# A change to a kernel

A Trainium2 kernel in Tile for eight cores. Each change is traced through the code before it is run; then its result is given, and at the end why.

## The inputs

From the reference program:

~~~python
D_MODEL = 1024
BATCH = 1
SEQ = 512
DEPTH = 1
GRID_W = 64
CTX_LEN = 256
EPS = 1e-6
N_MOD = 6
SGU_WIDTH = 1024
SGU_CHUNK = 128
SGU_GROUPS = 8
SGU_GROUP_DIM = SGU_WIDTH // SGU_GROUPS
GLA_HEADS = 4
GLA_KEY_DIM = D_MODEL // 2
GLA_VAL_DIM = D_MODEL
GLA_HEAD_K = GLA_KEY_DIM // GLA_HEADS
GLA_HEAD_V = GLA_VAL_DIM // GLA_HEADS
GLA_RANK = 16
GLA_GATE_NORMALIZER = 16.0
GLA_CHUNK = 64
D_FF = 2816
CONV_K = 3
IN_SPLITS = (SGU_WIDTH, SGU_WIDTH, GLA_KEY_DIM, GLA_VAL_DIM, D_MODEL, D_MODEL, GLA_KEY_DIM, GLA_VAL_DIM, 2 * GLA_RANK)
D_IN = sum(IN_SPLITS)
OFF_KVG = sum(IN_SPLITS[:6])
kernel_name = "hybrid_sgu_gla_convglu_prefix_dit"
_drawn_inputs = setup_float32
def setup_float32(seed: int = 0) -> dict:
    key = jax.random.key(0)
    ks = jax.random.split(key, 32)
    def nrm(k, shape, scale):
        return jax.random.normal(k, shape, jnp.float32) * scale
    def gain(k, shape):
        return 1.0 + nrm(k, shape, 0.1)
    D = D_MODEL
    return {
        "x": nrm(ks[0], (BATCH, SEQ, D), 1.0),
        "c": nrm(ks[1], (BATCH, D), 1.0),
        "ctx": nrm(ks[2], (BATCH, CTX_LEN, D), 1.0),
        "c_ctx": nrm(ks[3], (D,), 1.0),
        "w_ada": nrm(ks[4], (DEPTH, D, N_MOD * D), 0.5 * D ** -0.5),
        "b_ada": nrm(ks[5], (DEPTH, N_MOD * D), 0.01),
        "norm1_g": gain(ks[6], (DEPTH, D)),
        "norm2_g": gain(ks[7], (DEPTH, D)),
        "w_in": nrm(ks[8], (DEPTH, D, D_IN), D ** -0.5),
        "sgu_ln_g": gain(ks[9], (DEPTH, SGU_WIDTH)),
        "sgu_ln_b": nrm(ks[10], (DEPTH, SGU_WIDTH), 0.01),
        "sgu_w": nrm(ks[11], (DEPTH, SGU_GROUPS, SGU_CHUNK, SGU_CHUNK), 0.5 * SGU_CHUNK ** -0.5),
        "sgu_b": gain(ks[12], (DEPTH, SGU_GROUPS, SGU_CHUNK)),
        "gla_w2": nrm(ks[13], (DEPTH, 2, GLA_RANK, GLA_KEY_DIM), GLA_RANK ** -0.5),
        "gla_b2": nrm(ks[14], (DEPTH, 2, GLA_KEY_DIM), 0.1),
        "gla_norm_g": gain(ks[15], (DEPTH, GLA_VAL_DIM)),
        "w_br_a": nrm(ks[16], (DEPTH, SGU_WIDTH, D), SGU_WIDTH ** -0.5),
        "w_br_b": nrm(ks[17], (DEPTH, GLA_VAL_DIM, D), GLA_VAL_DIM ** -0.5),
        "w_o": nrm(ks[18], (DEPTH, D, D), D ** -0.5),
        "ffn_w_up": nrm(ks[19], (DEPTH, D, 2 * D_FF), D ** -0.5),
        "ffn_conv_w": nrm(ks[20], (DEPTH, CONV_K, CONV_K, D_FF), 1.0 / CONV_K),
        "ffn_conv_b": nrm(ks[21], (DEPTH, D_FF), 0.01),
        "ffn_w_down": nrm(ks[22], (DEPTH, D_FF, D), D_FF ** -0.5),
        "final_norm_g": gain(ks[23], (D,)),
    }
def setup_float32(seed=0):
    import zlib
    import numpy as np
    out = dict(_drawn_inputs(seed))
    spreads = {}
    factors = {'ctx': 4.032,
     'c_ctx': 6.136,
     'b_ada': 5.034,
     'sgu_ln_g': 8.0,
     'sgu_ln_b': 64.0,
     'sgu_b': 4.652,
     'gla_w2': 2.708,
     'gla_b2': 8.0,
     'gla_norm_g': 5.028,
     'ffn_conv_b': 31.983}
    for name, (base, spread) in spreads.items():
        noise = np.random.default_rng([zlib.crc32(name.encode()), seed]).standard_normal(out[name].shape)
        drawn = base * np.exp(spread * noise) if base else spread * noise
        out[name] = __import__('jax').numpy.asarray(drawn.astype(out[name].dtype))
    for name, factor in factors.items():
        out[name] = (out[name] * factor).astype(out[name].dtype)
    return out
def setup_inputs():
    return {k: jnp.asarray(v).astype(jnp.bfloat16) for k, v in setup_float32(0).items()}
~~~

## The kernel

This version passes the check below.

~~~python
from contextlib import ExitStack
from concourse import mybir
import concourse.bass as bass
from concourse.libnrt import PhysicalAddress, physical_to_logical_core_id
from concourse.replica_groups import get_dma_mask_from_physical
BF = mybir.dt.bfloat16
F32 = mybir.dt.float32
I32 = mybir.dt.int32
AF = mybir.ActivationFunctionType
OP = mybir.AluOpType
AX = mybir.AxisListType
ET = mybir.EngineType
RG = [list(range(8))]
C8 = ("core_a", "core_b", "hbm")
EPS = 1e-6
NV = 5
ALIAS = dict(tp0="vz0", tp1="vz1", tp2="gsd", pl0="osd", pl1="grv", th="hr0", gw="hr1", ca1="xs", ca2="xr", x1="junk", oall0="wbb", oall1="wba", oall2="hc", oall3="w_u", h2r3="hc", h2r2="w_vs", h2r1="w_k", ca0="w_q", h2r0="hT", ysd0="kT", ysd1="St", yrv0="wv", yrv1="hr1",
             x2="w_q", ge0="w_u", ge1="uT", x2q="hr0", x2w="kd", ysd2="wg", yrv2="Eb", yrv3="Ei", ysd3="Ec")
def input_shard_spec():
    return {
        "x": (None, C8, None),
        "c": (None, C8),
        "ctx": (None, C8, None),
        "c_ctx": (C8,),
        "w_ada": (None, C8, None),
        "sgu_ln_g": (None, C8),
        "sgu_ln_b": (None, C8),
        "sgu_w": (None, C8, None, None),
        "sgu_b": (None, C8, None),
        "gla_w2": (None, "hbm", None, ("core_a", "core_b")),
        "gla_b2": (None, "hbm", ("core_a", "core_b")),
        "ffn_conv_w": (None, None, None, C8),
        "ffn_conv_b": (None, C8),
        "ffn_w_down": (None, C8, None),
    }
def kernel(tc, ins, outs):
    nc = tc.nc
    V, S, G, T = nc.vector, nc.scalar, nc.gpsimd, nc.tensor
    pid = nc.partition_id(engines=[ET.SP, ET.DVE])
    x, ctx = ins["x"], ins["ctx"]
    SYNC = mybir.DependencyInfo(mybir.DependencyClass.Sync, mybir.DependencyReason.DATA)
    with tc.sbuf_pool(name="sb", bufs=1) as sb, ExitStack() as es:
        es.enter_context(tc.manual_schedule(engines={ET.PE, ET.DVE, ET.Activation, ET.Pool}))
        pst = es.enter_context(ExitStack())
        pp = [pst.enter_context(tc.psum_pool(name="psA", bufs=4))]
        psv = pst.enter_context(ExitStack())
        pV = psv.enter_context(tc.psum_pool(name="psV", bufs=4))
        def psum(name, shape=(128, 512), dt=F32):
            return pp[0].tile(list(shape), dt, name=name, tag="ps")
        def t_(name, shape, dt=BF):
            return sb.tile(list(shape), dt, name=name, tag=ALIAS.get(name, name))
        class Exchange:
            def __init__(self, items):
                self.items = items
                self.cm = tc.collective(replica_groups=RG, shared_outs=[r for r, _, _ in items], sems=len(items))
                self.cc = self.cm.__enter__()
                self.sems, self.incs = list(self.cc.sems), []
            def send(self):
                r, s, k = self.items[len(self.incs)]
                pat = dict(rearrange="R P S F -> S P R F") if k == "a2a" else dict(repeat="R p f -> S p R f")
                self.incs.append(self.cc.remote_dma_broadcast_einops(r, s, remote_sem=self.sems[len(self.incs)], **pat))
            def close(self):
                while len(self.incs) < len(self.items):
                    self.send()
                for (r, _, _), m, i in zip(self.items, self.sems, self.incs):
                    self.cc.wait_inc(m, i, acquire=[r])
                self.cm.__exit__(None, None, None)
        def xch(items):
            Exchange(items).close()
        def newton(name, src, scale, shape, fill=lambda i: None):
            xx, y, t, w = [t_(f"{name}_{q}", shape, F32) for q in "xytw"]
            V.tensor_scalar(out=xx[:], in0=src, scalar1=scale, scalar2=EPS, op0=OP.mult, op1=OP.add)
            V.tensor_scalar(out=y[:].bitcast(I32), in0=xx[:].bitcast(I32), scalar1=-0.5, scalar2=1597463007.0, op0=OP.mult, op1=OP.add)
            fill(1)
            V.tensor_tensor(out=t[:], in0=y[:], in1=y[:], op=OP.mult)
            fill(2)
            V.tensor_tensor(out=w[:], in0=t[:], in1=xx[:], op=OP.mult)
            V.tensor_scalar(out=t[:], in0=w[:], scalar1=0.375, scalar2=-1.25, op0=OP.mult, op1=OP.add)
            V.tensor_tensor(out=w[:], in0=t[:], in1=w[:], op=OP.mult)
            V.scalar_tensor_tensor(out=y[:], in0=w[:], scalar=1.875, in1=y[:], op0=OP.add, op1=OP.mult)
            return y
        def rsqrt(name, src, n, shape, more=None):
            xx, y = t_(f"{name}_x", shape, F32), t_(f"{name}_y", shape, F32)
            V.tensor_scalar(out=xx[:], in0=src, scalar1=n * EPS, scalar2=more, op0=OP.add, **({} if more is None else dict(op1=OP.add)))
            G.tensor_tensor(out=y[:], in0=xx[:], in1=mhalf[0:shape[0], 0:shape[1]], op=OP.pow)
            return y
        lds = []
        def ld(out, in_, w=4, after=None):
            i = nc.sync.dma_start(out=out, in_=in_)
            if after is not None:
                tc.add_manual_dep(i.ins, after.ins.name, SYNC, reason="behind the row exchange")
            if w and len(lds) >= w:
                tc.add_manual_dep(i.ins, lds[-w].ins.name, SYNC, reason="load window")
            lds.append(i)
        xr = t_("xr", [96, 1024])
        cc2 = t_("cc2", [128, 2])
        vr = t_("vr", [56, 128])
        dum = t_("dum", [128, 1], F32)
        V.memset(dum[:], 0.0)
        mhalf = t_("mhalf", [128, 64], F32)
        V.memset(mhalf[:], -0.5)
        epsc = t_("epsc", [128, 1], F32)
        V.memset(epsc[:], EPS)
        ld(xr[0:64, :], x[0])
        nc.scalar.dma_start(out=xr[64:96, :], in_=ctx[0])
        S.activation(dum[:], dum[:], AF.Tanh)
        nc.sync.dma_start(out=cc2[:, 0:1], in_=ins["c"].rearrange("o p -> p o"))
        nc.gpsimd.dma_start(out=cc2[:, 1:2], in_=ins["c_ctx"].rearrange("(p o) -> p o", o=1))
        wada = t_("wada", [128, 6144])
        ld(wada[:, 0:2048], ins["w_ada"][0][:, 0:2048], 0)
        win = ins["w_in"][0].rearrange("(k p) n -> p k n", p=128)
        wv = t_("wv", [128, 8, 272])
        ld(wv[:, :, 256:272], win[:, :, bass.ds((pid % 2) * 16 + 7168, 16)], 0)
        for h in range(2):
            ld(wv[:, 4 * h:4 * h + 4, 0:256], win[:, 4 * h:4 * h + 4, bass.ds((pid // 2) * 256 + 6144, 256)], 0)
        wk, wq, wu, wvs = [t_("w_" + n, [128, 8, 128]) for n in ("k", "q", "u", "vs")]
        h128 = (pid // 2) * 128
        w2 = t_("w2", [17, 128])
        nc.gpsimd.dma_start(out=vr[0:48, :], in_=ins["b_ada"].rearrange("o (r p) -> (o r) p", p=128))
        nc.gpsimd.dma_start(out=vr[48:56, :], in_=ins["norm1_g"].rearrange("o (r p) -> (o r) p", p=128))
        wg = t_("wg", [128, 8, 384])
        ident, ones, BD = [t_(n, [128, 128]) for n in ("ident", "ones", "BD")]
        mU, mL, mSU, mSL = [t_(n, [128, 128]) for n in ("mU", "mL", "mSU", "mSL")]
        V.memset(ones[:], 1.0)
        for m, op, c in ((ident, OP.is_equal, -1), (mU, OP.is_ge, 1), (mL, OP.is_ge, -1), (mSU, OP.is_gt, 1), (mSL, OP.is_gt, -1)):
            G.affine_select(out=m[:], in_=ones[:], pattern=[[c, 128]], compare_op=op, fill=0.0, base=0, channel_multiplier=-c)
        wu_zero = t_("wu_zero", [128, 512])
        V.memset(wu_zero[:], 0.0)
        fl8 = t_("fl8", [128, 8], F32)
        fl = t_("fl", [128, 2], F32)
        V.memset(fl8[:, 0::2], 0.0)
        V.memset(fl8[:, 1::2], 1.0)
        V.memset(BD[:], 0.0)
        V.memset(BD[0:64, 0:64], 1.0)
        V.memset(BD[64:128, 64:128], 1.0)
        gcol = t_("gcol", [128, 48], F32)
        V.memset(gcol[:, 8:32], 0.0)
        V.memset(gcol[:, 32:48], 0.5)
        V.tensor_copy(out=fl[:, 0:1], in_=fl8[:, bass.ds(pid, 1)])
        V.tensor_scalar(out=fl[:, 1:2], in0=fl[:, 0:1], scalar1=-1.0, scalar2=1.0, op0=OP.mult, op1=OP.add)
        vz = [t_(f"vz{i}", [128, 4, 256]) for i in range(2)]
        lrT = t_("lrT", [17, 6, 128])
        apad = [t_(f"apad{j}", [128, 10, 66]) for j in range(3)]
        TC = t_("TC", [128, 2, 128])
        tmp = t_("tmp", [128, 128])
        mc = t_("mc", [128, 2, 256])
        def blend(out, a, b):
            V.tensor_tensor(out=tmp[:], in0=b[:], in1=a[:], op=OP.subtract)
            V.scalar_tensor_tensor(out=out, in0=tmp[:], scalar=fl[:, 0:1], in1=a[:], op0=OP.mult, op1=OP.add)
        mS = t_("mS", [128, 1, 64])
        def masks():
            blend(TC[:, 0, :], mU, mL)
            V.tensor_tensor(out=TC[:, 0, :], in0=TC[:, 0, :], in1=BD[:], op=OP.mult)
            V.tensor_tensor(out=TC[:, 1, :], in0=BD[:], in1=TC[:, 0, :], op=OP.subtract)
        def masks_c():
            blend(mc[:, 0, 0:128], mSL, mSU)
            V.tensor_copy(out=mc[:, 1, 128:256], in_=mc[:, 0, 0:128])
            V.tensor_scalar(out=mc[:, 0, 128:256], in0=ones[:], scalar1=fl[:, 0:1], scalar2=None, op0=OP.mult)
            V.tensor_scalar(out=mc[:, 1, 0:128], in0=ones[:], scalar1=fl[:, 1:2], scalar2=None, op0=OP.mult)
            for h in (0, 64):
                V.tensor_copy(out=mS[h:h + 64, 0, :], in_=TC[h:h + 64, 0, h:h + 64])
        def warm(name, lhsT, n):
            p = psum(name)
            for _ in range(n):
                T.matmul(p[:], lhsT=lhsT, rhs=wu_zero[:], start=True, stop=True)
        warm("warm0", ones[:], 9)
        junk = t_("junk", [128, 1024])
        ss1 = t_("ss1", [96, 1], F32)
        ss2 = t_("ss2", [96, 1], F32)
        S.activation(junk[0:96, 0:512], xr[:, 0:512], AF.Square, accum_out=ss1[:])
        V.scalar_tensor_tensor(out=junk[0:96, 512:1024], in0=xr[:, 512:1024], scalar=1.0, in1=xr[:, 512:1024], op0=OP.mult, op1=OP.mult, accum_out=ss2[:])
        sc_e = t_("sc_e", [128, 2], F32)
        S.activation(sc_e[:], cc2[:], AF.Tanh, scale=0.5)
        ad1 = t_("ad1", [128, 32], F32)
        ad1r = t_("ad1r", [128, 8, 32], F32)
        hs = [t_(f"hs{h}", [128, 2, 192]) for h in range(2)]
        hr = [t_(f"hr{h}", [128, 8, 192]) for h in range(4)]
        X1 = Exchange([(ad1r[:], ad1[:], "ag")] + [(hr[i][:], hs[i // 2][:, i % 2, :], "ag") for i in range(4)])
        rv = rsqrt("rv", ss1[:], 1024, [96, 1], ss2[:])
        V.tensor_scalar(out=sc_e[:], in0=sc_e[:], scalar1=0.5, scalar2=0.5, op0=OP.mult, op1=OP.add)
        scb = t_("scb", [128, 2])
        V.tensor_tensor(out=scb[:], in0=sc_e[:], in1=cc2[:], op=OP.mult)
        ad_p = psum("ad_p", [128, 16, 2])
        for j in range(16):
            T.matmul(ad_p[:, j, :], lhsT=wada[:, j * 128:(j + 1) * 128], rhs=scb[:], start=True, stop=True)
        xs = t_("xs", [96, 1024])
        xs_p = [psum(f"xs_p{h}", [128, 4, 64], BF) for h in range(2)]
        xc_p = [pV.tile([128, 4, 32], BF, name=f"xc_p{h}", tag="pv") for h in range(2)]
        for h in range(2):
            V.tensor_scalar(out=xs[:, h * 512:h * 512 + 512], in0=xr[:, h * 512:h * 512 + 512], scalar1=rv[:], scalar2=32.0, op0=OP.mult, op1=OP.mult)
            if h == 1:
                V.tensor_copy(out=ad1[:], in_=ad_p[:].rearrange("p a b -> p (a b)"))
            for k in range(4):
                T.transpose(xs_p[h][:, k, :], xs[0:64, (4 * h + k) * 128:(4 * h + k + 1) * 128], ident[0:64, 0:64])
            for k in range(4):
                T.transpose(xc_p[h][:, k, :], xs[64:96, (4 * h + k) * 128:(4 * h + k + 1) * 128], ident[64:96, 64:96])
        for h in range(2):
            V.tensor_copy(out=hs[h][:, :, 0:128].rearrange("p a (k c) -> p a k c", k=2), in_=xs_p[h][:].rearrange("p (a k) c -> p a k c", a=2))
            hcopy = S.copy(out=hs[h][:, :, 128:192].rearrange("p a (k c) -> p a k c", k=2), in_=xc_p[h][:].rearrange("p (a k) c -> p a k c", a=2))
        X1.close()
        G.memset(vz[0][64:128], 0.0)
        G.memset(vz[1][0:64], 0.0)
        nc.gpsimd.dma_start(out=w2[0:16, :], in_=ins["gla_w2"][0, 0])
        nc.gpsimd.dma_start(out=w2[16:17, :], in_=ins["gla_b2"][0])
        vr2 = t_("vr2", [26, 128])
        nc.gpsimd.dma_start(out=vr2[0:8, :], in_=ins["norm2_g"].rearrange("o (r p) -> (o r) p", p=128))
        nc.gpsimd.dma_start(out=vr2[8:16, :], in_=ins["final_norm_g"].rearrange("(r p) -> r p", p=128))
        nc.gpsimd.dma_start(out=vr2[16:24, :], in_=ins["gla_norm_g"].rearrange("o (r p) -> (o r) p", p=128))
        nc.gpsimd.dma_start(out=vr2[24:25, :], in_=ins["sgu_ln_g"][:, :])
        nc.gpsimd.dma_start(out=vr2[25:26, :], in_=ins["sgu_ln_b"][:, :])
        sw = t_("sw", [128, 128])
        nc.gpsimd.dma_start(out=sw[:], in_=ins["sgu_w"][0, 0])
        bB = t_("bB", [128, 128])
        nc.gpsimd.dma_start(out=bB[:], in_=ins["sgu_ln_b"][0].partition_broadcast(128))
        bsB = t_("bsB", [128, 128])
        nc.gpsimd.dma_start(out=bsB[:], in_=ins["sgu_b"][0, 0].partition_broadcast(128))
        cwr = t_("cwr", [10, 352])
        nc.gpsimd.dma_start(out=cwr[0:9, :], in_=ins["ffn_conv_w"][0].rearrange("a b c -> (a b) c"))
        nc.gpsimd.dma_start(out=cwr[9:10, :], in_=ins["ffn_conv_b"][:, :])
        for wt, base in ((wk, 5632), (wq, 2048), (wvs, 1024), (wu, 0)):
            off = (h128 if base in (2048, 5632) else pid * 128) + base
            for h in range(2):
                ld(wt[:, 4 * h:4 * h + 4], win[:, 4 * h:4 * h + 4, bass.ds(off, 128)], 3, hcopy)
        for k in range(0, 8, 2):
            ld(wg[:, k:k + 2], win[:, k:k + 2, bass.ds(pid * 384 + 2560, 384)])
        for h in range(4):
            ld(wada[:, 2048 + 1024 * h:3072 + 1024 * h], ins["w_ada"][0][:, 2048 + 1024 * h:3072 + 1024 * h])
        wba, wbb, wo = [t_(n, [128, 8, 1024]) for n in ("wba", "wbb", "wo")]
        wos = ins["w_o"][0].rearrange("(k p) n -> p k n", p=128)
        for wt, nm in ((wba, "w_br_a"), (wbb, "w_br_b")):
            src = ins[nm][0].rearrange("(k p) n -> p k n", p=128)
            for k in range(8):
                ld(wt[:, k], src[:, k])
        for k in range(4):
            ld(wo[:, k], wos[:, k])
        wup = t_("wup", [128, 8, 704])
        wdn = t_("wdn", [128, 3, 1024])
        def late_loads(after):
            for k in range(4, 8):
                ld(wo[:, k], wos[:, k], 3, after)
            wus = ins["ffn_w_up"][0].rearrange("(k p) n -> p k n", p=128)
            p352 = pid * 352
            for k in range(0, 8, 2):
                for a in range(2):
                    ld(wup[:, k:k + 2, 352 * a:352 * a + 352], wus[:, k:k + 2, bass.ds(p352 + 2816 * a, 352)])
        v1_p = psum("v1_p", [128, 56], BF)
        T.transpose(v1_p[:], vr[0:56, :], ident[0:56, 0:56])
        vT = t_("vT", [128, 82], F32)
        V.tensor_copy(out=vT[:, 0:56], in_=v1_p[:])
        bada, n1g, n2g, fng = vT[:, 0:48], vT[:, 48:56], vT[:, 56:64], vT[:, 64:72]
        glg, sgg = vT[:, 72:80], vT[:, 80:81]
        warm("warm1", hs[1][:, 0, 0:128], 7)
        m1 = t_("m1", [128, 16, 2], F32)
        V.tensor_reduce(out=m1[:].rearrange("p a b -> p (a b)"), in_=ad1r[:].rearrange("p r f -> p f r"), axis=AX.X, op=OP.add)
        V.tensor_tensor(out=m1[:], in0=m1[:], in1=bada[:, 0:16].unsqueeze(2).to_broadcast([128, 16, 2]), op=OP.add)
        gs = t_("gs", [128, 8, 2], F32)
        V.scalar_tensor_tensor(out=gs[:], in0=m1[:, 8:16, :], scalar=1.0, in1=n1g.unsqueeze(2).to_broadcast([128, 8, 2]), op0=OP.add, op1=OP.mult)
        hT = t_("hT", [128, 8, 8, 64])
        hc = t_("hc", [128, 8, 8, 32])
        for k in range(8):
            src = hr[k // 2]
            j = k % 2
            V.tensor_scalar(out=hT[:, k], in0=src[:, :, j * 64:j * 64 + 64], scalar1=gs[:, k, 0:1], scalar2=m1[:, k, 0:1], op0=OP.mult, op1=OP.add)
            S.activation(hc[:, k], src[:, :, 128 + j * 32:160 + j * 32], AF.Identity, scale=gs[:, k, 1:2], bias=m1[:, k, 1:2])
        V.memset(lrT[:], 1.0)
        for j in range(3):
            V.memset(apad[j][:], 0.0)
        hTf = hT[:].rearrange("p k r c -> p k (r c)")
        hcf = hc[:].rearrange("p k r c -> p k (r c)")
        def rows(t, k):
            return hTf[:, k, t * 128:(t + 1) * 128] if t < 4 else hcf[:, k, (t - 4) * 128:(t - 3) * 128]
        def projT(name, w, rhs, n):
            p = psum(name)
            for k in range(8):
                T.matmul(p[:, 0:n], lhsT=w[:, k, :], rhs=rhs[:, k, :], start=(k == 0), stop=(k == 7))
            return p
        vcx = t_("vcx", [128, 2, 256])
        lr = t_("lr", [128, 6, 16])
        bigp = lambda name, shape: pV.tile(shape, F32, name=name, tag="pv")
        v_p = [bigp(f"v_p{t}", [128, 272])[:] for t in range(4)] + [psum(f"v_p{t}", [128, 272])[:] for t in (4, 5)]
        def val(t, ks):
            for k in ks:
                T.matmul(v_p[t], lhsT=rows(t, k), rhs=wv[:, k, :], start=(k == 0), stop=(k == 7))
        for k in range(7):
            for t in range(4):
                val(t, (k,))
        for t in range(4):
            val(t, (7,))
            V.tensor_copy(out=lr[:, t, :], in_=v_p[t][:, 256:272])
        for t in range(4):
            for i in range(2):
                V.tensor_copy(out=vz[i][64 * i:64 * i + 64, t, :], in_=v_p[t][64 * i:64 * i + 64, 0:256])
        for t in range(4, 6):
            val(t, range(8))
            S.copy(out=lr[:, t, :], in_=v_p[t][:, 256:272])
            S.copy(out=vcx[:, t - 4, :], in_=v_p[t][:, 0:256])
        masks()
        kT = t_("kT", [128, 8, 64])
        kTf = kT[:].rearrange("p n c -> p (n c)")
        kc = t_("kc", [128, 256])
        sp = t_("sp", [128, 6, 128])
        def lr_t(ts):
            p = psum(f"lr_p{ts[0]}", [16, len(ts), 128], BF)
            for i, t in enumerate(ts):
                T.transpose(p[:, i, :], lr[:, t, :], ident[:])
            S.copy(out=lrT[0:16, ts[0]:ts[-1] + 1, :], in_=p[:])
        def decay(ts):
            p = psum(f"z_p{ts[0]}", [128, len(ts), 128])
            for i, t in enumerate(ts):
                T.matmul(p[:, i, :], lhsT=lrT[:, t, :], rhs=w2[:], start=True, stop=True)
            S.activation(sp[:, ts[0]:ts[-1] + 1, :], p[:], AF.Softplus, scale=-1.0)
        lr_t(range(4))
        p = projT("k_p", wk, hTf, 512)
        V.tensor_copy(out=kTf, in_=p[:])
        lr_t(range(4, 6))
        decay(range(4))
        masks_c()
        p = projT("kc_p", wk, hcf, 256)
        V.tensor_copy(out=kc[:], in_=p[:, 0:256])
        decay(range(4, 6))
        mi_p = psum("mi_p", [128, 184], BF)
        v2_p, cw_p, swT_p = mi_p[:, 0:26], mi_p[:, 26:56].rearrange("p (j q) -> p j q", j=3), mi_p[:, 56:184]
        T.transpose(v2_p, vr2[:], ident[0:26, 0:26])
        cw = t_("cw", [128, 3, 10], F32)
        for j in range(3):
            n = 128 if j < 2 else 96
            T.transpose(cw_p[0:n, j, :], cwr[:, j * 128:j * 128 + n], ident[0:10, 0:10])
        T.transpose(swT_p, sw[:], ident[:])
        q_p, d_p = bigp("q_p", [128, 512])[:], bigp("d_p", [128, 264])
        b_p, c_p = bigp("b_p", [128, 4, 128]), bigp("c_p", [128, 4, 128])
        for t in range(4):
            T.matmul(c_p[:, t, :], lhsT=sp[:, t, :], rhs=TC[:, 1, :], start=True, stop=True)
        for t in range(4):
            T.matmul(b_p[:, t, :], lhsT=sp[:, t, :], rhs=TC[:, 0, :], start=True, stop=True)
        for t in range(2):
            T.matmul(d_p[:, 8:264], lhsT=sp[:, 4 + t, :], rhs=mc[:, t, :], start=(t == 0), stop=(t == 1))
        for t in range(4):
            T.matmul(d_p[:, 2 * t:2 * t + 2], lhsT=sp[:, t, :], rhs=BD[:, 0:128:64], start=True, stop=True)
        for k in range(8):
            T.matmul(q_p, lhsT=wq[:, k, :], rhs=hTf[:, k, :], start=(k == 0), stop=(k == 7))
        V.tensor_copy(out=vT[:, 56:82], in_=v2_p)
        V.tensor_copy(out=cw[:, 0:2, :], in_=cw_p[:, 0:2, :])
        V.tensor_copy(out=cw[0:96, 2, :], in_=cw_p[0:96, 2, :])
        swT = t_("swT", [128, 128])
        V.tensor_copy(out=swT[:], in_=swT_p)
        V.tensor_scalar(out=gcol[:, 0:8], in0=glg, scalar1=8.0, scalar2=None, op0=OP.mult)
        gsel = t_("gsel", [128, 6], F32)
        V.tensor_copy(out=gsel[:, 0:3], in_=gcol[:, bass.ds(pid * 3, 3)])
        V.tensor_copy(out=gsel[:, 3:6], in_=gcol[:, bass.ds(pid * 3 + 24, 3)])
        dg = t_("dg", [128, 9, 128])
        i16 = 1.0 / 16
        Eb, Ei, Ec = [t_(n, [128, 512]) for n in ("Eb", "Ei", "Ec")]
        dec = t_("dec", [128, 8], F32)
        Ex = t_("Ex", [128, 256])
        bf = b_p[:].rearrange("p t c -> p (t c)")
        S.activation(Ec[:], c_p[:].rearrange("p t c -> p (t c)"), AF.Exp, scale=-i16)
        S.activation(Ex[:], d_p[:, 8:264], AF.Exp, scale=-i16)
        S.activation(dec[:], d_p[:, 0:8], AF.Exp, scale=-i16)
        S.activation(Eb[:], bf, AF.Exp, scale=-i16)
        S.activation(Ei[:], bf, AF.Exp, scale=i16)
        qd, ki, kd = [t_(n, [128, 8, 64]) for n in ("qd", "ki", "kd")]
        kcd = t_("kcd", [128, 256])
        V.tensor_tensor(out=kd[:].rearrange("p n c -> p (n c)"), in0=kTf, in1=Ec[:], op=OP.mult)
        V.tensor_tensor(out=kcd[:], in0=kc[:], in1=Ex[:], op=OP.mult)
        ex_p = psum("ex_p", [128, 128])
        T.matmul(ex_p[:], lhsT=bB[:], rhs=swT[:], start=True, stop=True)
        extra = t_("extra", [128, 1, 128], F32)
        V.tensor_tensor(out=extra[:, 0, :], in0=ex_p[:], in1=bsB[:], op=OP.add)
        kp, kp2 = psum("kdr_p", [128, 4, 128], BF), psum("kcr_p", [128, 2, 128], BF)
        vs_p = []
        kdf = kd[:].rearrange("p n c -> p (n c)")
        for t in range(4):
            T.transpose(kp[:, t, :], kdf[:, t * 128:(t + 1) * 128], ident[:])
        for t in range(2):
            T.transpose(kp2[:, t, :], kcd[:, t * 128:(t + 1) * 128], ident[:])
        def vs_mm(ts):
            vs_p.append(psum(f"vs_p{ts[0]}", [128, 2, 128]))
            for t in ts:
                for k in range(8):
                    T.matmul(vs_p[-1][:, t % 2, :], lhsT=rows(t, k), rhs=wvs[:, k, :], start=(k == 0), stop=(k == 7))
        vs_mm(range(2))
        V.scalar_tensor_tensor(out=qd[:].rearrange("p n c -> p (n c)"), in0=q_p, scalar=128.0 ** -0.5, in1=Eb[:], op0=OP.mult, op1=OP.mult)
        kr = t_("kr", [128, 6, 128])
        V.tensor_copy(out=kr[:, 4:6], in_=kp2[:])
        V.tensor_copy(out=kr[:, 0:4], in_=kp[:])
        St = t_("St", [128, 8, 256])
        uc_p = psum("uc_p", [128, 256])
        for t in range(2):
            T.matmul(uc_p[:], lhsT=kr[:, 4 + t, :], rhs=vcx[:, t, :], start=(t == 0), stop=(t == 1))
        psv.close()
        pU = pst.enter_context(tc.psum_pool(name="psU", bufs=1, reuse_waits="tile"))
        U = pU.tile([128, 8, 256], F32, name="U", tag="U")
        for n in range(8):
            T.matmul(U[:, n, :], lhsT=kr[:, n // 2, :], rhs=vz[n % 2][:, n // 2, :], start=True, stop=True)
        vs_mm(range(2, 4))
        V.tensor_tensor(out=ki[:].rearrange("p n c -> p (n c)"), in0=kTf, in1=Ei[:], op=OP.mult)
        vsg = t_("vsg", [128, 4, 128])
        st = t_("st", [128, 8], F32)
        for i in range(4):
            S.activation(vsg[:, i, :], vs_p[i // 2][:, i % 2, :], AF.Gelu, accum_out=st[:, i:i + 1])
            S.activation(junk[:, 0:128], vsg[:, i, :], AF.Square, accum_out=st[:, 4 + i:5 + i])
        str_ = t_("str", [128, 8, 8], F32)
        xch([(str_[:], st[:], "ag")])
        u_p = projT("u_p", wu, hTf, 512)
        uT = t_("uT", [128, 512])
        S.activation(uT[:], u_p[:], AF.Gelu)
        sc_p = psum("sc_p", [128, 4, 64])
        for n in range(8):
            h = (n % 2) * 64
            T.matmul(sc_p[h:h + 64, n // 2, :], lhsT=ki[:, n, :], rhs=qd[:, n, :], start=True, stop=True)
        par = pid % 2
        slot = [par * (7 - t) + (1 - par) * t for t in range(8)]
        V.tensor_copy(out=St[:, bass.ds(slot[0], 1), :], in_=uc_p[:].unsqueeze(1))
        for t in range(7):
            s0, s1 = slot[t], slot[t + 1]
            V.scalar_tensor_tensor(out=St[:, bass.ds(s1, 1), :], in0=St[:, bass.ds(s0, 1), :], scalar=dec[:, bass.ds(s0, 1)],
                                   in1=U[:, bass.ds(s0, 1), :], op0=OP.mult, op1=OP.add)
        sm = t_("sm", [128, 4, 64])
        V.tensor_tensor(out=sm[:], in0=sc_p[:], in1=mS[:].to_broadcast([128, 4, 64]), op=OP.mult)
        gsd = t_("gsd", [128, 8, 3, 64])
        th, gw = t_("th", [128, 3, 512]), t_("gw", [128, 3, 512])
        def gate_mm(j, p, ks):
            for k in ks:
                T.matmul(p[:], lhsT=wg[:, k, j * 128:(j + 1) * 128], rhs=hTf[:, k, :], start=(k == 0), stop=(k == 7))
        def gate_act(j, p):
            S.activation(th[:, j, :], p[:], AF.Tanh, scale=0.5)
            S.activation(gw[:, j, :], p[:], AF.Identity, scale=gsel[:, j:j + 1], bias=gsel[:, 3 + j:4 + j])
        def gate_out(j):
            return V.scalar_tensor_tensor(out=gsd[:, :, j, :], in0=th[:, j, :].rearrange("p (r c) -> p r c", r=8), scalar=1.0,
                                   in1=gw[:, j, :].rearrange("p (r c) -> p r c", r=8), op0=OP.add, op1=OP.mult)
        f3 = lambda t: t[:].rearrange("p s a b -> p s (a b)")
        osd = t_("osd", [128, 8, 2, 64])
        orv = t_("orv", [128, 8, 2, 64])
        aT = t_("aT", [128, 8, 64])
        arv = t_("arv", [128, 8, 64])
        XA = Exchange([(f3(orv), f3(osd), "a2a"), (arv[:], aT[:], "a2a")])
        g_p0 = psum("g_p0")
        gate_mm(0, g_p0, range(4))
        for vt in range(2):
            op_ = psum(f"o_p{vt}", [128, 8, 64])
            vs_ = slice(vt * 128, vt * 128 + 128)
            for n in range(8):
                T.matmul(op_[:, n, :], lhsT=vz[n % 2][:, n // 2, vs_], rhs=sm[:, n // 2, :], start=True, stop=False)
                T.matmul(op_[:, n, :], lhsT=St[:, n, vs_], rhs=qd[:, n, :], start=False, stop=True)
            S.copy(out=osd[:, :, vt, :], in_=op_[:])
        XA.send()
        gate_mm(0, g_p0, range(4, 8))
        gate_act(0, g_p0)
        stt = t_("stt", [128, 8], F32)
        V.tensor_reduce(out=stt[:], in_=str_[:].rearrange("p r f -> p f r"), axis=AX.X, op=OP.add)
        V.tensor_scalar(out=stt[:], in0=stt[:], scalar1=1.0 / 1024, scalar2=None, op0=OP.mult)
        var = t_("var", [128, 4], F32)
        V.tensor_tensor(out=var[:], in0=stt[:, 0:4], in1=stt[:, 0:4], op=OP.mult)
        V.tensor_tensor(out=var[:], in0=stt[:, 4:8], in1=var[:], op=OP.subtract)
        rl = rsqrt("rl", var[:], 1, [128, 4])
        vh = t_("vh", [128, 4, 128])
        for t in range(4):
            V.tensor_scalar(out=vh[:, t, :], in0=vsg[:, t, :], scalar1=stt[:, t:t + 1], scalar2=rl[:, t:t + 1], op0=OP.subtract, op1=OP.mult)
        g_p1 = psum("g_p1")
        gate_mm(1, g_p1, range(4))
        s_p = psum("s_p", [128, 4, 128])
        for t in range(4):
            T.matmul(s_p[:, t, :], lhsT=vh[:, t, :], rhs=swT[:], start=True, stop=True)
        gate_mm(1, g_p1, range(4, 8))
        gate_act(1, g_p1)
        o8 = t_("o8", [128, 4, 2, 64])
        ov = orv[:].rearrange("p (h d) t c -> p h d t c", d=2)
        osq = t_("osq", [128, 4, 2, 64])
        sf = t_("sf", [128, 4, 128])
        V.scalar_tensor_tensor(out=sf[:], in0=s_p[:], scalar=sgg, in1=extra[:].to_broadcast([128, 4, 128]), op0=OP.mult, op1=OP.add)
        V.tensor_tensor(out=aT[:].rearrange("p r c -> p (r c)"), in0=sf[:].rearrange("p t c -> p (t c)"), in1=uT[:], op=OP.mult)
        XA.close()
        V.tensor_tensor(out=o8[:], in0=ov[:, :, 0], in1=ov[:, :, 1], op=OP.add)
        V.tensor_tensor(out=osq[:], in0=o8[:], in1=o8[:], op=OP.mult)
        gate_out(0)
        gate_out(1)
        pst.close()
        pp[0] = es.enter_context(tc.psum_pool(name="psC", bufs=8, reuse_waits="tile"))
        for i in range(4):
            psum(f"skip{i}")
        def gate_half(h):
            r4, sl = slice(4 * h, 4 * h + 4), slice(256 * h, 256 * h + 256)
            return V.scalar_tensor_tensor(out=gsd[:, r4, 2, :], in0=th[:, 2, sl].rearrange("p (r c) -> p r c", r=4), scalar=1.0,
                                          in1=gw[:, 2, sl].rearrange("p (r c) -> p r c", r=4), op0=OP.add, op1=OP.mult)
        g_p2 = [psum(f"g_p2{i}", [128, 256]) for i in range(2)]
        def g2_half(i):
            sl = slice(256 * i, 256 * i + 256)
            for k in range(8):
                T.matmul(g_p2[i][:], lhsT=wg[:, k, 256:384], rhs=hTf[:, k, sl], start=(k == 0), stop=(k == 7))
            S.activation(th[:, 2, sl], g_p2[i][:], AF.Tanh, scale=0.5)
            S.activation(gw[:, 2, sl], g_p2[i][:], AF.Identity, scale=gsel[:, 2:3], bias=gsel[:, 5:6])
        g2_half(0)
        g2_half(1)
        ssr_p = psum("ssr_p", [64, 4])
        for h in range(4):
            for t in range(2):
                T.matmul(ssr_p[:, h:h + 1], lhsT=osq[:, h, t, :], rhs=ones[:, 0:1], start=(t == 0), stop=(t == 1))
        xr_p = psum("xr_p", [128, 8, 64], BF)
        for k in range(8):
            T.transpose(xr_p[:, k, :], xr[0:64, k * 128:(k + 1) * 128], ident[0:64, 0:64])
        pA = psum("pA", [128, 8, 64])
        def own(p, w, r, ms=range(8), m0=0):
            for m in ms:
                for k in range(8):
                    T.matmul(p[:, m - m0, :], lhsT=w[:, k, m * 128:(m + 1) * 128], rhs=r[:, k, :], start=(k == 0), stop=(k == 7))
        ro = rsqrt("ro", ssr_p[:], 256, [64, 4])
        gate_half(0)
        late_loads(gate_half(1))
        grv = t_("grv", [128, 8, 3, 64])
        gates = grv[:].rearrange("p r t c -> p (r t) c")
        ad2 = t_("ad2", [128, 32], F32)
        ad2r = t_("ad2r", [128, 8, 32], F32)
        XG = Exchange([(f3(grv), f3(gsd), "a2a"), (ad2r[:], ad2[:], "ag")])
        XG.send()
        dro = t_("dro", [64, 4, 64])
        V.tensor_tensor(out=dro[:], in0=ident[0:64, 0:64].unsqueeze(1).to_broadcast([64, 4, 64]), in1=ro[:].unsqueeze(2).to_broadcast([64, 4, 64]), op=OP.mult)
        own(pA, wba, arv, range(2))
        ad2_p = psum("ad2_p", [128, 32])
        for j in range(32):
            T.matmul(ad2_p[:, j:j + 1], lhsT=wada[:, 2048 + j * 128:2048 + (j + 1) * 128], rhs=scb[:, 0:1], start=True, stop=True)
        S.copy(out=ad2[:], in_=ad2_p[:])
        own(pA, wba, arv, range(2, 3))
        rb_p = psum("rb_p", [128, 4, 1, 64])
        T.matmul(rb_p[:].rearrange("p h o c -> p (h o c)"), lhsT=ones[0:64, :], rhs=dro[:].rearrange("p h c -> p (h c)"), start=True, stop=True)
        own(pA, wba, arv, range(3, 8))
        XG.close()
        og = t_("og", [128, 4, 2, 64])
        V.tensor_tensor(out=og[:], in0=o8[:], in1=rb_p[:].to_broadcast([128, 4, 2, 64]), op=OP.mult)
        xT = t_("xT", [128, 8, 64])
        S.copy(out=xT[:], in_=xr_p[:])
        on = t_("on", [128, 8, 64])
        V.tensor_tensor(out=on[:], in0=og[:].rearrange("p h t c -> p (h t) c"), in1=gates[:, 0:8], op=OP.mult)
        tA, mg = t_("tA", [128, 8, 64]), t_("mg", [128, 8, 64])
        V.tensor_tensor(out=tA[:], in0=pA[:], in1=gates[:, 8:16], op=OP.mult)
        M3 = ((0, 3), (3, 7), (7, 8))
        S.activation(dum[:], dum[:], AF.Sqrt)
        for i, (a, b) in enumerate(M3):
            sl = slice(a, b)
            pB = psum(f"pB{i}", [128, b - a, 64])
            own(pB, wbb, on, range(a, b), a)
            V.tensor_tensor(out=mg[:, sl], in0=pB[:], in1=gates[:, 16 + a:16 + b], op=OP.mult)
            V.tensor_tensor(out=mg[:, sl], in0=mg[:, sl], in1=tA[:, sl], op=OP.add)
        m2 = t_("m2", [128, 32], F32)
        V.tensor_reduce(out=m2[:], in_=ad2r[:].rearrange("p r f -> p f r"), axis=AX.X, op=OP.add)
        V.tensor_tensor(out=m2[:], in0=m2[:], in1=bada[:, 16:48], op=OP.add)
        g1, sh2, sc2, g2 = [m2[:, 8 * i:8 * i + 8] for i in range(4)]
        gs2 = t_("gs2", [128, 8], F32)
        V.scalar_tensor_tensor(out=gs2[:], in0=sc2, scalar=1.0, in1=n2g, op0=OP.add, op1=OP.mult)
        x1 = t_("x1", [128, 8, 64], F32)
        x1g = t_("x1g", [128, 8, 64])
        n2q = t_("n2q", [128, 8, 64])
        n2p = psum("n2p", [128, 64])
        HP = ((0, 1), (1, 3), (3, 5), (5, 8))
        h2 = [t_(f"h2{i}", [128, b - a, 64]) for i, (a, b) in enumerate(HP)]
        h2r = [t_(f"h2r{i}", [128, 8, (b - a) * 64]) for i, (a, b) in enumerate(HP)]
        f2 = lambda t: t[:].rearrange("p k c -> p (k c)")
        XH = Exchange([(h2r[i][:], f2(h2[i]), "ag") for i in range(4)])
        X3 = ((0, 3), (3, 6), (6, 8))
        pY = [psum(f"pY{a}", [128, b - a, 64]) for a, b in X3]
        for c, d in ((0, 3), (3, 8)):
            for (a, b), p in zip(X3, pY):
                for m in range(a, b):
                    for k in range(c, d):
                        T.matmul(p[:, m - a, :], lhsT=wo[:, k, m * 128:(m + 1) * 128], rhs=mg[:, k, :], start=(k == 0 and m == a), stop=(k == 7 and m == b - 1))
        for (a, b), p in zip(X3, pY):
            sl, w = slice(a, b), b - a
            for m in range(a, b):
                V.scalar_tensor_tensor(out=x1[:, m], in0=p[:, m - a], scalar=g1[:, m:m + 1], in1=xT[:, m], op0=OP.mult, op1=OP.add)
            S.activation(n2q[:, sl], x1[:, sl], AF.Square)
            for k in range(a, b):
                T.matmul(n2p[:], lhsT=ones[:], rhs=n2q[:, k, :], start=(k == 0), stop=(k == 7))
        V.tensor_tensor(out=x1g[:], in0=x1[:], in1=gs2[:].unsqueeze(2).to_broadcast([128, 8, 64]), op=OP.mult)
        rn2 = t_("rn2", [128, 64], F32)
        S.activation(rn2[:], n2p[:], AF.Sqrt, scale=1.0 / 1024, bias=epsc[:])
        S.activation(dum[:], dum[:], AF.Gelu)
        warm("warm4", ident[:], 8)
        V.reciprocal(rn2[:], rn2[:])
        for i, (a, b) in enumerate(HP):
            V.tensor_tensor(out=h2[i][:], in0=x1g[:, a:b], in1=rn2[:].unsqueeze(1).to_broadcast([128, b - a, 64]), op=OP.mult)
            V.tensor_tensor(out=h2[i][:], in0=h2[i][:], in1=sh2[:, a:b].unsqueeze(2).to_broadcast([128, b - a, 64]), op=OP.add)
            XH.send()
        XH.close()
        for q in range(9):
            last = V.tensor_scalar(out=dg[0:96, q, 0:96], in0=ident[0:96, 0:96], scalar1=cw[0:96, 2, q:q + 1], scalar2=None, op0=OP.mult)
        for j in range(3):
            n = 128 if j < 2 else 96
            ld(wdn[0:n, j], ins["ffn_w_down"][0][128 * j:128 * j + n], 4, last)
        h2v = [h2r[i][:].rearrange("p r (k c) -> p k r c", c=64) for i in range(4)]
        PC = ((0, 4), (4, 6), (6, 7), (7, 8))
        ysd = [t_(f"ysd{i}", [128, 8, b - a, 64]) for i, (a, b) in enumerate(PC)]
        yrv = [t_(f"yrv{i}", [128, 8, (b - a) * 64]) for i, (a, b) in enumerate(PC)]
        XY = Exchange([(yrv[i][:], f3(ysd[i]), "a2a") for i in range(len(PC))])
        gsn = t_("gsn", [128, 3, 512])
        NJ = (128, 128, 96)
        pa = [psum(f"up_a{j}") for j in range(3)]
        pv = [psum(f"up_v{j}") for j in range(3)]
        def up(p, a, j, i):
            for k in range(*HP[i]):
                T.matmul(p[j][0:NJ[j], :], lhsT=wup[:, k, 352 * a + j * 128:352 * a + j * 128 + NJ[j]], rhs=h2v[i][:, k - HP[i][0]], start=(k == 0), stop=(k == 7))
        rc = lambda t: t.rearrange("p (r c) -> p r c", r=8)
        tap = lambda j, q: apad[j][0:NJ[j], q // 3:q // 3 + 8, q % 3:q % 3 + 64]
        ca = [t_(f"ca{j}", [128, 8, 64], F32) for j in range(2)]
        pl = [t_(f"pl{j}", [128, 8, 64], F32) for j in range(2)]
        ge = [t_(f"ge{j}", [128, 512]) for j in range(3)]
        nt = []
        def pad(j):
            S.copy(out=apad[j][0:NJ[j], 1:9, 1:65], in_=rc(pa[j][0:NJ[j], :]))
        def vtap(j, q):
            if q == 0:
                V.tensor_scalar(out=ca[j][:], in0=tap(j, 0), scalar1=cw[:, j, 0:1], scalar2=None, op0=OP.mult)
            else:
                V.scalar_tensor_tensor(out=ca[j][:], in0=tap(j, q), scalar=cw[:, j, q:q + 1], in1=ca[j][:], op0=OP.mult, op1=OP.add)
        def ptap(j, q):
            o = pl[j] if q == NV else t_(f"tp{len(nt) % 3}", [128, 8, 64], F32)
            nt.append(q)
            S.activation(o[:], tap(j, q), AF.Copy, scale=cw[:, j, q:q + 1])
            if q > NV:
                G.tensor_tensor(out=pl[j][:], in0=pl[j][:], in1=o[:], op=OP.add)
        def merge(j):
            V.tensor_tensor(out=ca[j][:], in0=ca[j][:], in1=pl[j][:], op=OP.add)
        def gelu(j, src):
            S.activation(ge[j][0:NJ[j], :], src, AF.Gelu, bias=cw[0:NJ[j], j, 9:10])
        def gate(j):
            V.tensor_tensor(out=gsn[0:NJ[j], j, :], in0=pv[j][0:NJ[j], :], in1=ge[j][0:NJ[j], :], op=OP.mult)
        flat = lambda t: t[:].rearrange("p r c -> p (r c)")
        for i, js in enumerate(((0, 1, 2), (0, 1), (0,), (0,))):
            for j in js:
                up(pa, 0, j, i)
        pad(0)
        for q in range(NV):
            vtap(0, q)
        ptap(0, 5)
        ptap(0, 6)
        for i in (2, 3):
            up(pa, 0, 1, i)
        pad(1)
        ptap(0, 7)
        ptap(0, 8)
        for i in (1, 2, 3):
            up(pa, 0, 2, i)
        pad(2)
        for i in range(4):
            up(pv, 1, 0, i)
        vtap(1, 0)
        vtap(1, 1)
        merge(0)
        for q in (5, 6, 7):
            ptap(1, q)
        gelu(0, flat(ca[0]))
        ptap(1, 8)
        cv = psum("cv2")
        for q in range(9):
            T.matmul(cv[0:96, :], lhsT=dg[0:96, q, 0:96], rhs=tap(2, q), start=(q == 0), stop=(q == 8))
        for j in (1, 2):
            for i in range(4):
                up(pv, 1, j, i)
        vtap(1, 2)
        gate(0)
        vtap(1, 3)
        vtap(1, 4)
        merge(1)
        gelu(2, cv[0:96, :])
        gelu(1, flat(ca[1]))
        gate(1)
        gate(2)
        S.activation(dum[:], dum[:], AF.Sqrt)
        for i, (a, b) in enumerate(PC):
            hv = 2 if i == 3 else 1
            r = 8 // hv
            dn = {(m, h): psum(f"dn{m}{h}", [128, r, 64]) for m in range(a, b) for h in range(hv)}
            for j, (m, h) in [(j, d) for j in range(2) for d in dn] + [(2, d) for d in dn]:
                n = 128 if j < 2 else 96
                T.matmul(dn[m, h][:].rearrange("p r c -> p (r c)"), lhsT=wdn[0:n, j, m * 128:(m + 1) * 128],
                         rhs=gsn[0:n, j, h * 256:h * 256 + r * 64], start=(j == 0), stop=(j == 2))
            for (m, h), p in dn.items():
                o = ysd[i][:, h * 4:h * 4 + r, m - a, :]
                if (m + h) % 2 == (i == 3):
                    S.activation(o, p[:], AF.Copy, scale=g2[:, m:m + 1])
                else:
                    V.tensor_scalar(out=o, in0=p[:], scalar1=g2[:, m:m + 1], scalar2=None, op0=OP.mult)
            XY.send()
        XY.close()
        x2 = t_("x2", [128, 8, 64], F32)
        x2q, x2w = t_("x2q", [128, 8, 64]), t_("x2w", [128, 8, 64])
        of_p = [psum(f"of_p{h}", [64, n, 128], BF) for h, n in enumerate((5, 3))]
        fs_p = psum("fs_p", [64, 1])
        def weigh(e, a, b):
            e.tensor_tensor(out=x2w[:, a:b], in0=x2[:, a:b], in1=fng[:, a:b].unsqueeze(2).to_broadcast([128, b - a, 64]), op=OP.mult)
        for i, (a, b) in enumerate(PC):
            sl, w = slice(a, b), b - a
            p2 = psum(f"p2{i}", [128, w, 64])
            for r in range(8):
                T.matmul(p2[:].rearrange("p m c -> p (m c)"), lhsT=ident[:], rhs=yrv[i][:, r, :], start=(r == 0), stop=(r == 7))
            V.tensor_tensor(out=x2[:, sl], in0=p2[:], in1=x1[:, sl], op=OP.add)
            S.activation(x2q[:, sl], x2[:, sl], AF.Square)
            if i == 0:
                weigh(G, a, b)
        weigh(V, *PC[1])
        weigh(V, 6, 8)
        for k in range(4):
            T.transpose(of_p[0][:, k, :], x2w[:, k, :], ident[:])
        for k in range(8):
            T.matmul(fs_p[:], lhsT=x2q[:, k, :], rhs=ones[:, 0:1], start=(k == 0), stop=(k == 7))
        for k in range(4, 8):
            T.transpose(of_p[k // 5][:, k % 5, :], x2w[:, k, :], ident[:])
        rf = t_("rf", [64, 2], F32)
        S.activation(rf[:, 0:1], fs_p[:], AF.Sqrt, scale=1.0 / 1024, bias=epsc[0:64, :])
        V.reciprocal(rf[:, 1:2], rf[:, 0:1])
        ofr = t_("ofr", [64, 1024])
        groups = ((1, 2), (4, 5, 6), (3,), (7,))
        oall = [t_(f"oall{i}", [64, len(g), 1024]) for i, g in enumerate(groups)]
        for h, e in enumerate((V, S)):
            hs_ = slice(640 * h, 640 + 384 * h)
            if e is V:
                V.tensor_scalar(out=ofr[:, hs_], in0=of_p[h][:].rearrange("p k c -> p (k c)"), scalar1=rf[:, 1:2], scalar2=None, op0=OP.mult)
            else:
                S.activation(ofr[:, hs_], of_p[h][:].rearrange("p k c -> p (k c)"), AF.Copy, scale=rf[:, 1:2])
        with tc.collective(replica_groups=RG, shared_outs=[o[:] for o in oall], sems=4) as cc:
            for arm in tc.SwitchCoreId([ET.Pool]):
                r = arm.logical % 8
                if r == 0:
                    cc.wait_entry_barrier(synchronizes=[o[:] for o in oall])
                    for i, g in enumerate(groups):
                        cc.wait_inc(cc.sems[i], 8 * len(g), acquire=[oall[i][:]])
                    continue
                phys = next(p for p in range(128) if physical_to_logical_core_id(p, arm.node_id_4) == arm.logical - r)
                pa = PhysicalAddress.from_phys(phys, node_id=arm.node_id_4)
                free = get_dma_mask_from_physical(int(arm) % 128, phys)
                mask = sum(1 << e for e in [e for e in range(16) if free >> e & 1][:8])
                i = next(i for i, g in enumerate(groups) if r in g)
                cc.remote_dma(oall[i][:, r - groups[i][0], :], ofr[:], remote_sem=cc.sems[i], pid=pa.pnc, routing_id=pa.rid, dma_engine_mask=mask)
        ov_ = outs[0][0].rearrange("(r p) f -> p r f", p=64)
        for arm in tc.SwitchCoreId([ET.SP, ET.Activation]):
            if arm.logical % 8 == 0:
                nc.sync.dma_start(out=ov_[:, 0], in_=ofr[:])
                for i, g in enumerate(groups):
                    (nc.sync if i in (0, 3) else nc.scalar).dma_start(out=ov_[:, g[0]:g[-1] + 1], in_=oall[i][:])
~~~

## The check

Each version is built for the chip and then run in the instruction-level simulator with its race detector on. The run must end, and the outputs must be finite and agree with the reference within bounds. A version can fail by a data race, a semaphore race, a deadlock, NaN or inf, wrong values, a read of memory that it has not written, or a refusal by the build. The simulator fills memory that was never written with NaN and refuses most reads of bytes that still belong to an earlier tile. Tile gives a tile its slot at its first write; tiles of one tag take their slots in the order in which the code first writes them, while other ready work may be reordered; a deadlock over slots is found when the kernel is built. The race detector takes semaphore waits and drains, with what follows from them, as order. Queue order serves between TensorE's matmuls and transposes, except in the row-tile case below; on another engine it does not order a compute instruction's write after an earlier compute instruction's read, whatever the distance. It also counts as data races, when nothing orders them, two engines on one PSUM bank and 32-partition quadrant, reads included; two matmuls from different row tiles of one tiling mode into one bank and quadrant; and two Pool instructions in which different Q7 cores both read or both write the same 16 partitions, the cores being counted from each operand's start partition. A wait on an engine's compute instruction covers its earlier compute instructions. Most reads of SBUF or PSUM bytes last written under another tensor's name are refused, padding included.

## Change 1, to the kernel above

~~~diff
--- before.py
+++ after.py
@@ -54,16 +54,20 @@
                 self.items = items
                 self.cm = tc.collective(replica_groups=RG, shared_outs=[r for r, _, _ in items], sems=len(items))
                 self.cc = self.cm.__enter__()
-                self.sems, self.incs = list(self.cc.sems), []
+                self.sems, self.incs, self.seen = list(self.cc.sems), [], 0
             def send(self):
                 r, s, k = self.items[len(self.incs)]
                 pat = dict(rearrange="R P S F -> S P R F") if k == "a2a" else dict(repeat="R p f -> S p R f")
                 self.incs.append(self.cc.remote_dma_broadcast_einops(r, s, remote_sem=self.sems[len(self.incs)], **pat))
+            def wait(self):
+                i = self.seen
+                self.cc.wait_inc(self.sems[i], self.incs[i], acquire=[self.items[i][0]])
+                self.seen += 1
             def close(self):
                 while len(self.incs) < len(self.items):
                     self.send()
-                for (r, _, _), m, i in zip(self.items, self.sems, self.incs):
-                    self.cc.wait_inc(m, i, acquire=[r])
+                while self.seen < len(self.items):
+                    self.wait()
                 self.cm.__exit__(None, None, None)
         def xch(items):
             Exchange(items).close()
@@ -223,7 +227,7 @@
                 ld(wt[:, 4 * h:4 * h + 4], win[:, 4 * h:4 * h + 4, bass.ds(off, 128)], 3, hcopy)
         for k in range(0, 8, 2):
             ld(wg[:, k:k + 2], win[:, k:k + 2, bass.ds(pid * 384 + 2560, 384)])
-        for h in range(4):
+        for h in range(3):
             ld(wada[:, 2048 + 1024 * h:3072 + 1024 * h], ins["w_ada"][0][:, 2048 + 1024 * h:3072 + 1024 * h])
         wba, wbb, wo = [t_(n, [128, 8, 1024]) for n in ("wba", "wbb", "wo")]
         wos = ins["w_o"][0].rearrange("(k p) n -> p k n", p=128)
@@ -470,6 +474,11 @@
         V.scalar_tensor_tensor(out=sf[:], in0=s_p[:], scalar=sgg, in1=extra[:].to_broadcast([128, 4, 128]), op0=OP.mult, op1=OP.add)
         V.tensor_tensor(out=aT[:].rearrange("p r c -> p (r c)"), in0=sf[:].rearrange("p t c -> p (t c)"), in1=uT[:], op=OP.mult)
         XA.close()
+        grv = t_("grv", [128, 8, 3, 64])
+        gates = grv[:].rearrange("p r t c -> p (r t) c")
+        ad2 = t_("ad2", [128, 24], F32)
+        ad2r = t_("ad2r", [128, 8, 24], F32)
+        XG = Exchange([(f3(grv), f3(gsd), "a2a"), (ad2r[:], ad2[:], "ag")])
         V.tensor_tensor(out=o8[:], in0=ov[:, :, 0], in1=ov[:, :, 1], op=OP.add)
         V.tensor_tensor(out=osq[:], in0=o8[:], in1=o8[:], op=OP.mult)
         gate_out(0)
@@ -506,17 +515,12 @@
         ro = rsqrt("ro", ssr_p[:], 256, [64, 4])
         gate_half(0)
         late_loads(gate_half(1))
-        grv = t_("grv", [128, 8, 3, 64])
-        gates = grv[:].rearrange("p r t c -> p (r t) c")
-        ad2 = t_("ad2", [128, 32], F32)
-        ad2r = t_("ad2r", [128, 8, 32], F32)
-        XG = Exchange([(f3(grv), f3(gsd), "a2a"), (ad2r[:], ad2[:], "ag")])
         XG.send()
         dro = t_("dro", [64, 4, 64])
         V.tensor_tensor(out=dro[:], in0=ident[0:64, 0:64].unsqueeze(1).to_broadcast([64, 4, 64]), in1=ro[:].unsqueeze(2).to_broadcast([64, 4, 64]), op=OP.mult)
         own(pA, wba, arv, range(2))
-        ad2_p = psum("ad2_p", [128, 32])
-        for j in range(32):
+        ad2_p = psum("ad2_p", [128, 24])
+        for j in range(24):
             T.matmul(ad2_p[:, j:j + 1], lhsT=wada[:, 2048 + j * 128:2048 + (j + 1) * 128], rhs=scb[:, 0:1], start=True, stop=True)
         S.copy(out=ad2[:], in_=ad2_p[:])
         own(pA, wba, arv, range(2, 3))
@@ -540,10 +544,10 @@
             own(pB, wbb, on, range(a, b), a)
             V.tensor_tensor(out=mg[:, sl], in0=pB[:], in1=gates[:, 16 + a:16 + b], op=OP.mult)
             V.tensor_tensor(out=mg[:, sl], in0=mg[:, sl], in1=tA[:, sl], op=OP.add)
-        m2 = t_("m2", [128, 32], F32)
+        m2 = t_("m2", [128, 24], F32)
         V.tensor_reduce(out=m2[:], in_=ad2r[:].rearrange("p r f -> p f r"), axis=AX.X, op=OP.add)
-        V.tensor_tensor(out=m2[:], in0=m2[:], in1=bada[:, 16:48], op=OP.add)
-        g1, sh2, sc2, g2 = [m2[:, 8 * i:8 * i + 8] for i in range(4)]
+        V.tensor_tensor(out=m2[:], in0=m2[:], in1=bada[:, 16:40], op=OP.add)
+        g1, sh2, sc2 = [m2[:, 8 * i:8 * i + 8] for i in range(3)]
         gs2 = t_("gs2", [128, 8], F32)
         V.scalar_tensor_tensor(out=gs2[:], in0=sc2, scalar=1.0, in1=n2g, op0=OP.add, op1=OP.mult)
         x1 = t_("x1", [128, 8, 64], F32)
@@ -582,6 +586,7 @@
         XH.close()
         for q in range(9):
             last = V.tensor_scalar(out=dg[0:96, q, 0:96], in0=ident[0:96, 0:96], scalar1=cw[0:96, 2, q:q + 1], scalar2=None, op0=OP.mult)
+        ld(wada[:, 5120:6144], ins["w_ada"][0][:, 5120:6144], 4, last)
         for j in range(3):
             n = 128 if j < 2 else 96
             ld(wdn[0:n, j], ins["ffn_w_down"][0][128 * j:128 * j + n], 4, last)
@@ -589,7 +594,8 @@
         PC = ((0, 4), (4, 6), (6, 7), (7, 8))
         ysd = [t_(f"ysd{i}", [128, 8, b - a, 64]) for i, (a, b) in enumerate(PC)]
         yrv = [t_(f"yrv{i}", [128, 8, (b - a) * 64]) for i, (a, b) in enumerate(PC)]
-        XY = Exchange([(yrv[i][:], f3(ysd[i]), "a2a") for i in range(len(PC))])
+        ad3, ad3r, g2 = t_("ad3", [128, 8], F32), t_("ad3r", [128, 8, 8], F32), t_("g2", [128, 8], F32)
+        XY = Exchange([(ad3r[:], ad3[:], "ag")] + [(yrv[i][:], f3(ysd[i]), "a2a") for i in range(len(PC))])
         gsn = t_("gsn", [128, 3, 512])
         NJ = (128, 128, 96)
         pa = [psum(f"up_a{j}") for j in range(3)]
@@ -651,6 +657,11 @@
         cv = psum("cv2")
         for q in range(9):
             T.matmul(cv[0:96, :], lhsT=dg[0:96, q, 0:96], rhs=tap(2, q), start=(q == 0), stop=(q == 8))
+        ad3_p = psum("ad3_p", [128, 8])
+        for j in range(8):
+            T.matmul(ad3_p[:, j:j + 1], lhsT=wada[:, 5120 + j * 128:5248 + j * 128], rhs=scb[:, 0:1], start=True, stop=True)
+        S.copy(out=ad3[:], in_=ad3_p[:])
+        XY.send()
         for j in (1, 2):
             for i in range(4):
                 up(pv, 1, j, i)
@@ -663,6 +674,9 @@
         gelu(1, flat(ca[1]))
         gate(1)
         gate(2)
+        XY.wait()
+        V.tensor_reduce(out=g2[:], in_=ad3r[:].rearrange("p r f -> p f r"), axis=AX.X, op=OP.add)
+        V.tensor_tensor(out=g2[:], in0=g2[:], in1=bada[:, 40:48], op=OP.add)
         S.activation(dum[:], dum[:], AF.Sqrt)
         for i, (a, b) in enumerate(PC):
             hv = 2 if i == 3 else 1
~~~

### Trace

Step 1. The hunks in order.
- `Exchange` gains `self.seen` and `wait()`, and `close()` loops over what is not yet waited on.
- The early `wada` load loop goes from 4 trips to 3.
- `grv`, `gates`, `ad2`, `ad2r` and `XG` move up behind `XA.close()`. `ad2` and `ad2r` narrow from 32 to 24 columns.
- The old block goes. `ad2_p` becomes `[128, 24]` with 24 matmuls.
- `m2` narrows to 24, the bias slice becomes `bada[:, 16:40]`, and `g2` leaves the list.
- A load of `wada[:, 5120:6144]` is added behind `last`.
- `ad3`, `ad3r` and `g2` are new tiles. `XY` gets a fifth item in front, so `sems=5`.
- A PSUM tile `ad3_p` on tag "ps", eight matmuls, a ScalarE copy and an `XY.send()` come after the `cv` matmuls.
- `XY.wait()` and two VectorE instructions that form `g2` come after `gate(2)`.

Step 2. `Exchange` counts. For X1, XA, XG, XH and `xch`, `seen` is 0 at `close()`, so items 0 to n-1 are waited on in the old order with the same `sems[i]`, `incs[i]` and acquire. For XY, the first `send()` finds `len(self.incs)` = 0 and takes `(ad3r, ad3, "ag")`. `wait()` uses index 0, already appended, and sets `seen` = 1. The four sends in the `PC` loop use indices 1, 2, 3, 4, which are the items `yrv0` to `yrv3`. `close()` sends nothing and waits on 1 to 4. Within one `Exchange` each semaphore has one item and one wait, so no wait can be met by the increments of another item of that `Exchange`.

Step 3. Columns of `wada`. The three early trips write 2048:3072, 3072:4096 and 4096:5120. The 24 matmuls read from 2048 (j = 0), 3584 (j = 12) and 4992:5120 (j = 23), all loaded. The late part reads 5120 + j·128 to 5248 + j·128, so j = 0 reads 5120:5248 and j = 7 reads 6016:6144, inside the late load. That load writes columns that nothing read before, so there is no write after read to order. No `ALIAS` value is "wada", so the tile still owns its slot; `scb` has a tag of its own too.

Step 4. Does the modulation keep its meaning? Formerly `g2` was `m2[:, 24:32]`, with weights from column 2048 + 3072 = 5120 and bias from `bada` 16 + 24 = 40. Now the weights start at 5120 and the bias is `bada[:, 40:48]`. `g1`, `sh2` and `sc2` remain `m2` columns 0:8, 8:16 and 16:24. Each core has 128 rows of `w_ada`, so its product is partial. `ad3r[128, 8, 8]`, reduced over r by "p r f -> p f r", gives the sum over cores. `V.tensor_copy(out=vT[:, 0:56], in_=v1_p[:])` wrote the bias columns. The values agree.

Step 5. The new load's waits. It depends on `last`, a VectorE instruction that needs only `ident` and `cw`, and on `lds[-4]`, a `wup` load. The `wdn` loads follow behind the same `last`. None of these needs `ad3_p`, so no cycle arises. The early list is one shorter, but the window is counted from the end.

Step 6. Could the extra PSUM tile jam the eight slots? First writes run `pY0, pY3, pY6, n2p, warm4, up_a0, up_a1, up_a2, up_v0, cv2, ad3_p, up_v1, up_v2, dn…`. Eight back from `ad3_p` is `pY6`, read by the `x1` instructions. `up_v1` meets `n2p`, read by the Sqrt, and `up_v2` meets `warm4`, which has no reader. `dn00` to `dn20` meet `up_a0` to `up_a2`, read by the `pad` copies. `dn30` meets `up_v0`, read by `gate(0)`. `dn40` meets `cv2`, read by `gelu(2)`, and `dn50` meets `ad3_p`, read by `S.copy(out=ad3[:], in_=ad3_p[:])`. `dn60` meets `up_v1`, then `dn70` meets `up_v2` and `dn71` meets `dn00`. Every reader precedes its successor's writer in the code, and none needs a later TensorE instruction. If a slot is taken by freedom instead of rotation, at most eight of these are live before `dn`, so that also holds.

Step 7. `ad3_p` as PSUM content. Eight one-column matmuls, each with `start=True`, share one bank. The Trainium skill's PSUM page says such a start clears the written bits over the bank, not the data. Nothing accumulates across columns, so all eight sums survive. The tile has its own bank, and ScalarE reads it after the writes through Tile's dependency.

Step 8. Is there a hang around `XY.wait()`? The send of `ad3` needs the ScalarE copy, which follows `ptap(1, 8)` and `gelu(0)`. That copy needs TensorE's `ad3_p`, which stands behind `cv` and needs `pad(2)` and `dg`, both earlier. No core's send of `ad3` depends on its own wait, so every core makes that send before `XY.wait()` must end. VectorE's `g2` work stands behind `gate(2)`, and what follows it, the `ysd` evacuations, is what later sends need. Pool additions for `pl[1]` precede the wait in Pool order, so `merge(1)` is not held. No circle exists.

Step 9. The first XY send now comes earlier, so are the receivers' `yrv` slots free? `yrv0` follows `wv` (read by `val`), `yrv1` follows `gw` (last read by `gate_half(1)`), and `yrv2` and `yrv3` follow `Eb` and `Ei` (read for `qd` and `ki`). All those reads stand before `XH`, and `XY` is still opened at its old place. The `yrv` payloads still go in the `PC` loop. `ad3r` has a fresh slot.

Step 10. `XG` opened early. `XA.close()` stands before it, so no two exchanges overlap. `grv` is the first tile on its tag and `pl1` comes later. `gsd` is filled by `gate_out` and `gate_half` before `XG.send()`, and `ad2` by the copy before the send in `XG.close()`. `pst.close()` and the opening of `psC` now fall inside the open collective. How the collective treats a pool change is not printed, but its operands are all SBUF tiles of `sb`.

Step 11. Operands and space. `ad3` at eight fp32 columns has the shape of `st`, which `xch` already sends to `[128, 8, 8]`. `g2[:, m:m + 1]` is an fp32 per-partition scalar, legal for both engines. The tiles `ad2`, `ad2r` and `m2` lose 32 + 256 + 32 bytes per partition, and `ad3`, `ad3r` and `g2` add 32 + 256 + 32, so the total is unchanged.

Step 12. No fault was met. The riskiest new access is the VectorE reduction of `ad3r` while XY is still open; `self.cc.wait_inc(self.sems[i], self.incs[i], acquire=[self.items[i][0]])` closes it with its own semaphore. What remains is builder behaviour around a wait between sends and around the pool change in XG. The forecast is a pass.

Verdict before the run: it passes the check (chance of passing: 86 in 100).

### Result

The version passed the check.

## Why change 1 passed

A near version failed with a data race:

~~~text
concourse.bass_interp.WorkerRaceCondition: Worker process crashed during simulation: 1 (exit code 1), 3 (exit code 1), 5 (exit code 1), 6 (exit code 1), 7 (exit code 1)
Worker 1 raised bass_rust.RaceCondition: Multi-core race on ad3r_1171: prior op issued by core 2, current op issued by core 0 (detected on core 0)
READ(ad3r_1171) without proper synchronization with prior op WRITE(ad3r_1171) that updates collective_6_88 to 18, but this READ only waited on collective_6_88 >= 16.
[cut]
~~~

From that version to this one:

~~~diff
--- before.py
+++ after.py
@@ -55,14 +55,18 @@
                 self.cm = tc.collective(replica_groups=RG, shared_outs=[r for r, _, _ in items], sems=len(items))
                 self.cc = self.cm.__enter__()
-                self.sems, self.incs = list(self.cc.sems), []
+                self.sems, self.incs, self.seen = list(self.cc.sems), [], 0
             def send(self):
                 r, s, k = self.items[len(self.incs)]
                 pat = dict(rearrange="R P S F -> S P R F") if k == "a2a" else dict(repeat="R p f -> S p R f")
                 self.incs.append(self.cc.remote_dma_broadcast_einops(r, s, remote_sem=self.sems[len(self.incs)], **pat))
+            def wait(self):
+                i = self.seen
+                self.cc.wait_inc(self.sems[i], self.incs[i], acquire=[self.items[i][0]])
+                self.seen += 1
             def close(self):
                 while len(self.incs) < len(self.items):
                     self.send()
-                for (r, _, _), m, i in zip(self.items, self.sems, self.incs):
-                    self.cc.wait_inc(m, i, acquire=[r])
+                while self.seen < len(self.items):
+                    self.wait()
                 self.cm.__exit__(None, None, None)
         def xch(items):
@@ -671,4 +675,5 @@
         gate(1)
         gate(2)
+        XY.wait()
         V.tensor_reduce(out=g2[:], in_=ad3r[:].rearrange("p r f -> p f r"), axis=AX.X, op=OP.add)
         V.tensor_tensor(out=g2[:], in0=g2[:], in1=bada[:, 40:48], op=OP.add)
~~~

The easiest break is VectorE's first read of `ad3r`, which eight cores push into while `XY` is still open. By the settled rule, `wait_inc` as called here executes nothing: it makes this core's later accesses of the `acquire=` buffer, not its earlier ones, wait for the count. The declaration must therefore stand in the code before the read. `XY.wait()` puts it directly before `V.tensor_reduce(out=g2[:], in_=ad3r[:]...`, with `acquire=[self.items[i][0]]`, and index 0 is `ad3r`.

The near version lacked that line, and `wait` did not exist. Its only `wait_inc` calls for an `Exchange` item stood in `close()`, and `XY.close()` comes after the `PC` loop, too late for this read. The message fits: core 2's WRITE of `ad3r_1171` takes `collective_6_88` to 18, while core 0's READ had waited only for 16. A sender adds 2, so 18 is one sender's step above 16. The 16 is likely left from an earlier use of that semaphore, in which case the full count for this push would be 32 (not run).

The wait on index 0 is not repeated, because `close()` starts at `self.seen`, then 1, and makes only the four later waits. The `yrv` sends still take indices 1 to 4, in item order.

On a chip. No chip run of this version is shown, and a pass in the simulator leaves that open.

The trace in hindsight. The forecast was right. Steps 2 and 12 decided it: index 0 is `ad3r`, and its `wait_inc` stands before the reduction. One false point is in step 8, "precede the wait in Pool order": this `wait_inc` executes nothing and holds no engine, so the wait has no place in Pool order; the no-hang conclusion stands without it. The other recounts hold: columns 5120:6144, `ad3_p` eight first writes after `pY6`, and 320 bytes both removed and added. Step 10 left open the pool change inside the open collective; the pass settles it for the build and the simulator. Step 12's doubt about a wait between sends is settled likewise.

To carry over. When a received buffer is read before its exchange is closed, check that a `wait_inc` naming that buffer in `acquire=` stands earlier in the code than the read; a later one in `close()` does not cover it.
